# A change to a kernel

A Trainium2 kernel in raw Bass for eight cores. Each change is traced through the code before it is run; then its result is given, and at the end why.

## The inputs

From the reference program:

~~~python
D_MODEL = 1024
BATCH = 1
SEQ = 1024
DEPTH = 1
HY_WIDTH = 768
HY_ORDER = 2
HY_SHORT_CONV = 3
HY_EMB_DIM = 33
HY_FILTER_HIDDEN = 64
HY_FAST_DECAY = 0.3
HY_SLOW_DECAY = 1.5
HY_DECAY_TARGET = 1e-2
HY_MOD_SHIFT = 0.0
HEAD_DIM = 64
HEADS_PER_GROUP = 8
DILATED_GROUPS = ((128, 1), (512, 4), (2048, 16))
N_GROUPS = 3
AT_HEADS = N_GROUPS * HEADS_PER_GROUP
AT_QKV = AT_HEADS * HEAD_DIM
AT_WIDTH = HEADS_PER_GROUP * HEAD_DIM
BAND_BLOCK = 64
NORM_EPS = 1e-6
NEG_INF = -1e30
IN_COLS = 3 * HY_WIDTH + HY_WIDTH + 3 * AT_QKV + AT_WIDTH + 2 * D_MODEL
kernel_name = 'hybrid_hyena_dilated_attn_encoder_block'
_drawn_inputs = setup_inputs
def setup_inputs(seed: int = 0) -> dict:
    key = jax.random.key(seed)
    ks = jax.random.split(key, 20)
    f32 = jnp.float32
    def nrm(k, shape, scale):
        return jax.random.normal(k, shape, f32) * scale
    return {
        'x': nrm(ks[0], (BATCH, SEQ, D_MODEL), 1.0),
        'norm_g': 1.0 + nrm(ks[1], (DEPTH, D_MODEL), 0.05),
        'w_in': nrm(ks[2], (DEPTH, D_MODEL, IN_COLS), D_MODEL ** -0.5),
        'b_in': nrm(ks[3], (DEPTH, IN_COLS), 0.02),
        'conv_w': nrm(ks[4], (DEPTH, HY_SHORT_CONV, 3 * HY_WIDTH), HY_SHORT_CONV ** -0.5),
        'conv_b': nrm(ks[5], (DEPTH, 3 * HY_WIDTH), 0.02),
        'hf_w1': nrm(ks[6], (DEPTH, HY_EMB_DIM, HY_FILTER_HIDDEN), HY_EMB_DIM ** -0.5),
        'hf_b1': nrm(ks[7], (DEPTH, HY_FILTER_HIDDEN), 0.02),
        'hf_w2': nrm(ks[8], (DEPTH, HY_FILTER_HIDDEN, HY_FILTER_HIDDEN), HY_FILTER_HIDDEN ** -0.5),
        'hf_b2': nrm(ks[9], (DEPTH, HY_FILTER_HIDDEN), 0.02),
        'hf_w3': nrm(ks[10], (DEPTH, HY_FILTER_HIDDEN, HY_FILTER_HIDDEN), HY_FILTER_HIDDEN ** -0.5),
        'hf_b3': nrm(ks[11], (DEPTH, HY_FILTER_HIDDEN), 0.02),
        'hf_w4': nrm(ks[12], (DEPTH, HY_FILTER_HIDDEN, HY_ORDER * 2 * HY_WIDTH), 0.02),
        'hf_freq': 1.0 + nrm(ks[13], (DEPTH, HY_FILTER_HIDDEN), 0.05),
        'hy_skip': nrm(ks[14], (DEPTH, HY_ORDER, HY_WIDTH), 0.1),
        'q_norm_g': 1.0 + nrm(ks[15], (DEPTH, HEAD_DIM), 0.05),
        'k_norm_g': 1.0 + nrm(ks[16], (DEPTH, HEAD_DIM), 0.05),
        'w_hy_out': nrm(ks[17], (DEPTH, HY_WIDTH, D_MODEL), HY_WIDTH ** -0.5),
        'w_at_out': nrm(ks[18], (DEPTH, AT_WIDTH, D_MODEL), AT_WIDTH ** -0.5),
        'w_out': nrm(ks[19], (DEPTH, D_MODEL, D_MODEL), D_MODEL ** -0.5),
    }
def setup_inputs(seed=0):
    import zlib
    import numpy as np
    out = dict(_drawn_inputs(seed))
    spreads = {}
    factors = {'hf_b1': 4.566,
     'hf_b2': 4.061,
     'hf_b3': 3.887,
     'q_norm_g': 8.0,
     'k_norm_g': 8.0,
     'hf_freq': 2.681}
    for name, (base, spread) in spreads.items():
        noise = np.random.default_rng([zlib.crc32(name.encode()), seed]).standard_normal(out[name].shape)
        drawn = base * np.exp(spread * noise) if base else spread * noise
        out[name] = jnp.asarray(drawn.astype(out[name].dtype))
    for name, factor in factors.items():
        out[name] = (out[name] * factor).astype(out[name].dtype)
    return out
~~~

## The kernel

This version passes the check below. Parts that the changes do not touch are left out, as marked.

~~~python
from contextlib import ExitStack
import concourse.bass as bass
from concourse import mybir
F32 = mybir.dt.float32
F32R = mybir.dt.float32r
ACT = mybir.ActivationFunctionType
ALU = mybir.AluOpType
CORES = 8
P = 128
D = 1024
S = 1024
KT = D // P
HY = 768
HYT = HY // P
# ... lines 15 to 20 left out
COL_GATE_HY = 3 * HY
COL_QKV = 4 * HY
# ... lines 23 to 38 left out
CH = 128
CHUNKS = HY // CH
# ... lines 41 to 53 left out
class Panels:
# ... lines 55 to 66 left out
    def add_split(self, high, low):
        at = len(self.split)
        self.split.append(tuple(a.take(f"{self.name}_split{at}_{part}", [P, self.ELEMS], F32R)[:] for part, a in (("high", high), ("low", low))))
    def add_raw(self, arena):
        self.raw.append(arena.take(f"{self.name}_raw{len(self.raw)}", [P, self.ELEMS]))
    def load(self, eng, u, free=None):
        b = PANEL_RAWS[u]
        before = [n for n in range(u) if PANEL_RAWS[n] == b]
# ... lines 75 to 80 left out
    def high(self, act, u, free=None):
# ... lines 82 to 91 left out
class OutPanels:
    SLOT = (2, 0, 1, 2, 0, 1, 2, 3, 4)
    AT, HY, OUT = range(0, 2), range(2, 5), range(5, 9)
# ... lines 95 to 101 left out
    def load(self, eng, u):
# ... lines 103 to 105 left out
    def high(self, act, u):
# ... lines 107 to 120 left out
def normalise(nc, ps, keep, arena, over, io):
    xa, xb = keep["xa"], keep["xb"]
    sq, cols_in, cols_p, eps, panels = keep["sq"], keep["cols_in"], keep["cols_p"], keep["eps"], keep["panels"]
# ... lines 124 to 129 left out
    with ExitStack() as ctx:
# ... lines 131 to 136 left out
        with nc.Block() as block:
            @block.sync
            def _(sync):
# ... lines 140 to 143 left out
                for u in range(panels.n_raw):
                    panels.load(sync, u)
# ... lines 146 to 162 left out
            def _(act):
# ... lines 164 to 172 left out
                def high(t):
# ... lines 174 to 179 left out
                for t in range(KT):
# ... lines 181 to 183 left out
                    if t + 1 == KT:
                        panels.high(act, 0)
                    if t >= 1:
                        high(t - 1)
                high(KT - 1)
            @block.vector
            def _(dve):
# ... lines 191 to 193 left out
                def scale(t):
                    dve.wait_ge(rstd_done, t + 1)
                    dve.scalar_tensor_tensor(xt[:, t, :], xt[:, t, :], stat[:, 2, t:t + 1], gain[:], ALU.mult, ALU.mult).then_inc(scaled, 1)
# ... lines 197 to 217 left out
                dve.tensor_scalar(keep["q_gain"][:], keep["q_gain"][:], cols_p[:, ROW_QG:ROW_QG + 1], None, ALU.mult).then_inc(gains_ready, 1)
# ... lines 219 to 239 left out
def hyena_in(nc, ps, keep, arena, later, io, v_tok, x1_tok):
    xa, xb, xe, panels = keep["xa"], keep["xb"], keep["xe"], keep["panels"]
    ident, cols_in, cols_p, h_t, x2g = keep["sq"][:, 0, :], keep["cols_in"], keep["cols_p"], keep["h_t"], keep["x2g"]
# ... lines 243 to 255 left out
    with ExitStack() as ctx:
# ... lines 257 to 264 left out
        with nc.Block() as block:
            @block.sync
            def _(sync):
# ... lines 268 to 275 left out
                for u in range(panels.n_raw, SIDES // 2 + panels.n_raw):
                    panels.load(sync, u)
# ... lines 278 to 359 left out
            def _(act):
# ... lines 361 to 393 left out
                for n in range(SIDES):
                    if n % 2 == 0:
                        u = n // 2 + 1
                        panels.high(act, u, (proj_done, 2 * (u - 1)) if u >= 2 else None)
# ... lines 398 to 409 left out
            def _(dve):
                def taps(n, out, sources, count):
                    tap = [cols_p[:, n + 18 * j:n + 18 * j + 1] for j in range(3)]
                    shift = cols_p[:, ROW_CONV_B + n:ROW_CONV_B + n + 1]
                    dve.tensor_scalar(out, sources[0], tap[0], shift, ALU.mult, ALU.add).then_inc(conv_step, 1)
                    dve.wait_ge(conv_step, count + 1)
                    dve.scalar_tensor_tensor(out, sources[1], tap[1], out, ALU.mult, ALU.add).then_inc(conv_step, 1)
                    dve.wait_ge(conv_step, count + 2)
                    dve.scalar_tensor_tensor(out, sources[2], tap[2], out, ALU.mult, ALU.add).then_inc(conv_done, 1)
                def convolve(n):
# ... lines 420 to 424 left out
                    else:
# ... lines 426 to 429 left out
                        dve.tensor_tensor(before, before, mask[:], ALU.mult).then_inc(conv_step, 1)
                        dve.wait_ge(conv_step, 2 * FULL + 3 * i + 1)
                        taps(n, x2g[:, i, :], [z[:, n % 2, 1 + at:1 + at + P] for at in (LEFT, OWN, RIGHT)], 2 * FULL + 3 * i + 1)
                def mlp_layer(n):
# ... lines 434 to 441 left out
                    next_step(dve.tensor_scalar(arg_x[:], src, cols_p[:, ROW_HF + n:ROW_HF + n + 1], cols_p[:, ROW_HF + 3:ROW_HF + 4],
                                                ALU.add, ALU.mult))
                    next_step(dve.tensor_scalar(turns[:], arg_x[:], INV_2PI, ROUND, ALU.mult, ALU.add))
                    next_step(dve.tensor_scalar(turns[:], turns[:], -ROUND, None, ALU.add))
                    for part in TWO_PI:
                        next_step(dve.scalar_tensor_tensor(arg_x[:], turns[:], -part, arg_x[:], ALU.mult, ALU.add))
                    next_step(dve.tensor_scalar(arg_x[:], arg_x[:], PI_BELOW, -PI_BELOW, ALU.min, ALU.max))
                def scale_tile(i):
# ... lines 450 to 453 left out
                    for h in range(2):
                        x = xt[:, i % 2, 512 * h:512 * h + 512]
                        dve.scalar_tensor_tensor(x, x, stat[:, 2, i:i + 1], gain[h][:], ALU.mult, ALU.mult).then_inc(xe_by_dve, 1)
# ... lines 457 to 496 left out
def in_panels(w):
    out = [columns(w, first, 256) for first in range(0, 3 * HY, 256)]
# ... lines 499 to 502 left out
def own_inputs(nc, ps, keep, arena, later, io, mix):
    xa, xe, panels, ident, cols_p, eps = keep["xa"], keep["xe"], keep["panels"], keep["sq"][:, 0, :], keep["cols_p"], keep["eps"]
    k_t, q_t, val, x2g = keep["k_t"], keep["q_t"], keep["val"], keep["x2g"]
# ... lines 506 to 526 left out
        before = [n for n in range(at) if PANEL_SLOTS[U0 + n] == PANEL_SLOTS[U0 + at]]
# ... lines 528 to 564 left out
    with ExitStack() as ctx:
# ... lines 566 to 577 left out
        with nc.Block() as block:
            @block.sync
            def _(sync):
                for u in range(U0 + panels.n_raw, UNTIL):
                    panels.load(sync, u, (row_full, first_row[LAST_NATURAL + 1]))
# ... lines 583 to 633 left out
            def _(act):
                def split(u):
                    panels.high(act, u, free(u))
# ... lines 637 to 663 left out
            def _(dve):
# ... lines 665 to 687 left out
                def scale(i):
# ... lines 689 to 693 left out
                    dve.tensor_tensor(by_head, by_head, norm[0:w, r % RING, 2, :].unsqueeze(2).to_broadcast([w, HEADS, HD]), ALU.mult).then_inc(normed, 1)
                def turn(r):
                    kind, g = ROW_JOBS[rows[turned_rows[r]][0]]
                    if kind == "q":
                        dve.wait_ge(turned, r + 1)
                        dve.tensor_tensor(q_t[:, :, g, :], ps[:, TURN_BANK + r % 2, :].rearrange("p (a n) -> p a n", a=PAIRS),
                                          keep["q_gain"][:].unsqueeze(2).to_broadcast([P, PAIRS, P]), ALU.mult).then_inc(turn_kept, 1)
                    elif kind == "hy":
                        dve.wait_ge(turned, r + 1)
                        x = x2g[:, 2 * g:2 * g + 2, :]
                        dve.tensor_tensor(x, x, ps[:, TURN_BANK + r % 2, 0:2 * P].rearrange("p (a n) -> p a n", a=2), ALU.mult).then_inc(turn_kept, 1)
# ... lines 705 to 711 left out
class MixInputs:
    def __init__(self, ctx, nc, low, early, io, v_tok, x1_tok):
# ... lines 714 to 726 left out
        self.w4 = low.take("w4_all", [P, 2, HY])
# ... lines 728 to 731 left out
        self.inv_own2 = low.take("inv_own2", [P, 4, P])
# ... lines 733 to 737 left out
        self.own_rows = low.take("own_rows", [P, 4, P])
        self.zero = low.take("zero_taps", [P, 2, 2 * CH])
        assert at_w4 == early[0]
        self.w4z = Arena(nc, early[1], early[1] + 4 * Panels.ELEMS).take("w4_zero", [HD + 1, 2 * HY])
# ... lines 742 to 754 left out
        self.m_parts = [late.take(f"merged_{n}", [P, KT, P], F32R) for n in ("high", "low")]
# ... lines 756 to 764 left out
        last = len(panels.sources)
# ... lines 766 to 773 left out
    def load_first(self, eng, zero_ready):
# ... lines 775 to 780 left out
        eng.dma_start(self.inv_own2[:], self.io["inv_own2"]).then_inc(self.dft_in, 16)
# ... lines 782 to 802 left out
    step("taps", 0, 3)
    step("turn", 2)
    step("filter", 0, 2)
    step("weigh", 1)
    step("filter", 0, 3)
    step("score", 4)
    step("exp", 4)
    step("taps", 1, 0)
    step("turn", 3)
    step("taps", 1, 1)
    step("weigh", 2)
    step("first", 0, 0, 0)
    step("score", 5)
    step("first", 0, 0, 1)
    step("exp", 5)
    step("turn", 4)
    step("spectrum", 0, 0)
    step("spectrum", 0, 1)
    step("weigh", 3)
    step("spectrum", 0, 2)
    step("spectrum", 0, 3)
    step("score", 6)
    step("exp", 6)
    step("spectrum", 0, 4)
    step("spectrum", 0, 5)
    step("turn", 5)
    step("spectrum", 0, 6)
    step("spectrum", 0, 7)
    step("weigh", 4)
    step("filter", 1, 0)
    step("score", 7)
    step("exp", 7)
    step("taps", 1, 2)
    step("turn", 6)
    step("filter", 1, 1)
    step("weigh", 5)
    step("taps", 1, 3)
    step("turn", 7)
    step("filter", 1, 2)
    step("weigh", 6)
    step("filter", 1, 3)
    step("weigh", 7)
    step("gate")
def lead_steps(step):
    step("second", 0, 0, 0)
    step("second", 0, 0, 1)
    step("out")
    step("first", 1, 0, 0)
    step("first", 1, 0, 1)
    step("taps", 2, 0)
    step("inverse", 0, 0)
    step("second", 0, 0, 2)
    step("second", 0, 0, 3)
    step("taps", 2, 1)
    for g in range(4):
        step("spectrum", 1, g)
    step("inverse", 0, 1)
    for g in range(4, 8):
        step("spectrum", 1, g)
def mix_period(step, k):
    c, b, f, e = k, k + 1, k + 2, k + 3
# ... lines 864 to 907 stand in the diff
    of(b, "second", 0, 3)
    of(f, "first", 0, 1)
    if f + 1 == CHUNKS:
# ... lines 911 to 923 stand in the diff
    for g in range(2):
        of(f, "spectrum", g)
    of(c, "second", 1, 2)
    for g in range(2, 4):
        of(f, "spectrum", g)
    of(c, "second", 1, 3)
    if f + 1 == CHUNKS:
        step("high", 0)
# ... lines 932 to 939 stand in the diff
    of(e, "taps", 1)
# ... lines 941 to 946 stand in the diff
        of(f, "spectrum", g)
def end_steps(step):
    step("up", 4, 1)
    for h in range(2):
        step("merge", h)
        step("turn_merged", h)
    for u in OutPanels.OUT:
        step("up", u)
    step("store")
def all_steps(step):
    attention_steps(step)
    lead_steps(step)
    for k in range(CHUNKS + 1):
        mix_period(step, k)
    end_steps(step)
def step_counts():
    order, nth, seen = {}, {}, {}
    def count(*step):
        seen[step[0]] = seen.get(step[0], 0) + 1
        order[step], nth[step] = len(order), seen[step[0]]
    all_steps(count)
    def latest(step, name, *args):
        same = lambda s: s[0] == name and all(a is None or a == b for a, b in zip(args, s[1:]))
        return max([nth[s] for s in order if same(s) and order[s] < order[step]], default=0)
    return nth, latest
WHOLE = [t for t in range(NV) if VALUE_TILES[t][3] == P]
SHORT = [t for t in range(NV) if VALUE_TILES[t][3] < P]
def attend_and_mix(ctx_all, nc, ps, keep, high, mix, io, out_rows, stored, late_gate):
    k_t, q_t, val, at_gate, ident, stat = keep["k_t"], keep["q_t"], keep["val"], keep["at_gate"], keep["sq"][:, 0, :], keep["stat"]
    o_high, o_low = keep["o_parts"]
    sc, og, p_t, p_short, dist = mix.scores, mix.out_gated, mix.p_t, mix.p_short, mix.dist
    h_t, x2g = keep["h_t"], keep["x2g"]
    y_high, y_low = keep["y_parts"]
    dft, inv_own1, inv_own2, spectra, ybuf, filt = mix.dft, mix.inv_own1, mix.inv_own2, mix.spectra, mix.ybuf, mix.filt
    v, x1, dec, w4, w4z, tapped, stage_f, folded = mix.v, mix.x1, mix.dec, mix.w4, mix.w4z, mix.tapped, mix.stage_f, mix.folded
    dft_in, w4_in, zero_in, dec_in, v_in, x1_in = mix.dft_in, mix.w4_in, mix.zero_in, mix.dec_in, mix.v_in, mix.x1_in
    own_rows, zero = mix.own_rows, mix.zero
    at_stage = high.at
    stages = [high.take(f"stage_data_{n}", [P, NJ, 2, CH]) for n in "ab"]
    mids = (mix.mid_a, high.take("data_mid_b", [P, NM, CH]))
    at_mid_t = high.at
    mid_t = high.take("data_mid_t", [P, NM, CH])
    back = high.take("data_back", [P, NJ, 2, CH])
    u = high.take("u_chunk", [P, NJ, CH])
    prods = high.take("products", [P, 2, 4, 2 * CH])
    y_own = high.take("y_own", [P, P])
    panels = OutPanels(ctx_all, nc, io, (mix.at_raw, at_stage), mix.at_split + [at_mid_t, mix.at_late])
    gates, x_own, merged, branch = keep["mix"], mix.x_own, mix.merged, mix.branch
    m_high, m_low = mix.m_parts
    half = lambda t: slice(64 * t, 64 * t + 64)
    m1 = lambda j, h, t: dft[half(t), j, half(h)]
    m2 = lambda kind, c: dft[:, 8 + kind, half(c)]
    i1 = lambda kind, c, side: dft[half(side), 11 + 2 * kind + c, :]
    i2 = lambda j, h, t: dft[half(t), 15 + j, half(h)]
    QUADS = [(t, h, t if h == 0 else 1 - t) for h in range(2) for t in range(2)]
    flat = lambda ap: ap.rearrange("p a c -> p (a c)") if len(ap.shape) == 3 else ap.rearrange("p a b c -> p (a b c)")
# ... lines 1003 to 1008 stand in the diff
    y_count = lambda i: 2 * i + (i + 3) // 4
    with ExitStack() as ctx:
        zero_full, zero_ready, taps_full, row_cleared, taps_ready, folded_ready, f_full, f_kept, k_full, k_kept = sems(
            ctx, nc, "zero_full", "zero_ready", "taps_full", "row_cleared", "taps_ready", "folded_ready", "f_full", "f_kept", "k_full",
            "k_kept")
        sc_full, sc_ready, neg_ready, exp_done, pt_full, pt_kept, pv_done, rden_ready, o_ready, ot_full, ot_high, ot_low = sems(
            ctx, nc, "sc_full", "sc_ready", "neg_ready", "exp_done", "pt_full", "pt_kept", "pv_done", "rden_ready", "o_ready",
            "ot_full", "ot_high", "ot_low")
        [late_ready] = sems(ctx, nc, "late_gate_ready")
        last_gate, gate_full, gate_bias = late_gate
        sent_f = sems(ctx, nc, *[f"sent_f{j}" for j in range(NJ)])
        sent_d = [[sems(ctx, nc, f"sent_{'ab'[o]}{n}_even", f"sent_{'ab'[o]}{n}_odd") for n in range(2)] for o in range(2)]
        back_in = [sems(ctx, nc, f"back_in{n}_even", f"back_in{n}_odd") for n in range(2)]
        d_full, d_kept, x_full, prod_done, y_done, i_full, i_kept, r_full, r_used = sems(
            ctx, nc, "d_full", "d_kept", "x_full", "prod_done", "y_done", "i_full", "i_kept", "r_full", "r_used")
        x_own_in, at_gated, hy_full, branch_ready, merged_ready, m_turned, m_high_done, m_low_done, sum_full, o_added = sems(
            ctx, nc, "x_own_in", "at_gated", "hy_full", "branch_ready", "merged_ready", "m_turned", "m_high_done", "m_low_done", "sum_full", "o_added")
        own_full, own_kept, own_done, y_ready, y_high_done, y_low_done = sems(
            ctx, nc, "own_full", "own_kept", "own_done", "y_ready", "y_high_done", "y_low_done")
        def regroup_class(eng, c, o, n, classes):
            eng.wait_ge(d_kept, nth["first", c, o, n])
            if n == 0 and c:
                eng.wait_ge(x_full, nth["second", c - 1, o, 3])
            for j in range(4 * n, 4 * n + 4):
                if j in classes:
                    eng.dma_start(mids[o][class_rows(j)].rearrange("q m c -> q (m c)"), flat(stages[o][:, j:j + 1])).then_inc(sent_d[o][n][j % 2], 16)
        def regroup_time(eng, c, classes):
            eng.wait_ge(i_kept, 2 * c + 2)
            if c:
                eng.wait_ge(r_full, 2 * c)
            for j in range(NJ):
                if j in classes:
                    eng.dma_start(flat(back[:, j:j + 1]), mid_t[class_rows(j)].rearrange("q m c -> q (m c)")).then_inc(back_in[j // 4][j % 2], 16)
        def regroup_filter(eng, c, n, j):
            eng.wait_ge(f_kept, 4 * c + n + 1)
            if n == 0 and c:
                eng.wait_ge(k_full, 8 * c)
            eng.dma_start(filt[class_rows(j)].rearrange("q m o c -> q (m o c)"), flat(stage_f[:, j])).then_inc(sent_f[j], 16)
        with nc.Block() as block:
            @block.sync
            def _(sync):
                def load_dec_end(c):
                    sync.wait_ge(taps_ready, 4 * c)
                    mix.load_dec(sync, c, 2)
                    mix.load_dec(sync, c, 3)
                def gate():
                    sync.wait_ge(zero_ready, 2 * ZERO_PARTS)
                    mix.load_x1(sync, 0)
                def taps(c, n):
                    if n == 1 and c + 1 < CHUNKS:
                        sync.wait_ge(taps_ready, 4 * c + 2)
                        mix.load_dec(sync, c + 1, 0)
                        mix.load_dec(sync, c + 1, 1)
                def second(c, o, g):
                    if o == 1 and g == 0 and c + 3 < CHUNKS:
                        load_dec_end(c + 3)
                    if o == 1 and g == 1:
                        if c + 1 < CHUNKS:
                            sync.wait_ge(r_used, 2 * c + 2)
                            mix.load_x1(sync, c + 1)
                        if c + 3 < CHUNKS:
# ... lines 1070 to 1084 left out
                def load(u):
                    if u == 0:
                        sync.wait_ge(folded_ready, 2 * 4 * CHUNKS)
                    elif u == 1:
                        for n in range(2):
                            for odd in range(2):
                                sync.wait_ge(sent_d[0][n][odd], 32 * CHUNKS)
                    panels.load(sync, u)
                    if u == 2:
                        sync.wait_ge(taps_ready, 4 * CHUNKS)
                        sync.wait_ge(r_used, 2 * CHUNKS - 2)
# ... lines 1096 to 1102 left out
                do = dict(gate=gate, taps=taps, second=second, first=first, inverse=inverse, filter=filter, spectrum=spectrum, load=load, store=store)
# ... lines 1104 to 1125 left out
            def _(pe):
# ... lines 1127 to 1158 left out
                def zero_taps(o):
# ... lines 1160 to 1162 left out
                    pe.matmul(ps[0:1, 0, :], h_t[0:HD, 0:1], w4z[0:HD, HY * o:HY * o + 512], start=True, stop=True)
                    pe.matmul(ps[0:1, 1, 0:HY - 512], h_t[0:HD, 0:1], w4z[0:HD, HY * o + 512:HY * (o + 1)], start=True, stop=True).then_inc(zero_full, 1)
# ... lines 1165 to 1257 left out
                                last = pe.matmul(out[:, CH:2 * CH], m2(1, r), mids[o][:, 2, :], start=True, stop=True)
                    last.then_inc(x_full, 1)
                def inverse(c, s):
                    pe.wait_ge(y_done, y_count(nth["second", c, 0, 2 * s + 1]))
                    if s:
                        pe.wait_ge(i_kept, 2 * c + s)
                    elif c:
                        pe.wait_ge(d_kept, nth["first", c - 1, 1, 1])
                    else:
                        pe.wait_ge(ot_high, 1)
                        pe.wait_ge(ot_low, 1)
                    for r in range(2):
                        for side in range(2):
                            y = ybuf[half(side), 2 * s:2 * s + 2, r, :]
                            out = ps[:, 6 + side, :]
                            if s or side:
                                last = pe.matmul(out, i1(1, r, side), y, start=(r == 0), stop=(r == 1), skip_group_check=True)
                            else:
                                pe.matmul(out[:, 0:CH], i1(0, r, side), y[:, 0, 0:CH], start=(r == 0), stop=(r == 1), skip_group_check=True)
                                pe.matmul(out[:, CH:2 * CH], i1(1, r, side), y[:, 0, CH:2 * CH], start=False, stop=(r == 1), skip_group_check=True)
                                pe.matmul(out[:, 2 * CH:4 * CH], i1(1, r, side), y[:, 1, :], start=False, stop=(r == 1), skip_group_check=True)
                    last.then_inc(i_full, 1)
                def last_product(c, n):
                    bank = (4, 6)[n]
                    step = ("last", c, n)
                    if n == 0:
                        pe.wait_ge(prod_done, latest(step, "second"))
                        pe.wait_ge(y_ready, latest(step, "own_last"))
                    else:
                        pe.wait_ge(i_kept, latest(step, "inverse"))
                        if c:
                            pe.wait_ge(own_kept, c)
                    for odd in range(2):
                        pe.wait_ge(back_in[n][odd], 32 * (c + 1))
                    for j0 in (4 * n, 4 * n + 2):
                        for h in range(2):
                            for j in (j0, j0 + 1):
                                for t in range(2):
                                    last = pe.matmul(ps[half(1 - t if j % 2 else t), bank + j % 2, (j % 4 // 2) * CH:(j % 4 // 2 + 1) * CH],
                                                     i2(j, h, t), back[half(t), j, h, :], start=(h == 0), stop=(h == 1), skip_group_check=True)
                    last.then_inc(r_full, 1)
                def own(c):
                    by_group = c + 1 == CHUNKS
                    if not by_group:
                        pe.wait_ge(y_done, y_count(nth["second", c, 1, 3]))
                    pe.wait_ge(i_kept, latest(("own", c), "inverse"))
                    pe.wait_ge(d_kept, nth["first", c, 1, 1])
                    for r, g in [(r, g) for g in range(4) for r in range(2)] if by_group else [(r, g) for r in range(2) for g in range(4)]:
                        if by_group and r == 0:
                            pe.wait_ge(y_done, y_count(nth["second", c, 1, g]))
                        for side in range(2):
                            out = ps[32 * g:32 * g + 32, 6 + side, 0:2 * CH]
                            y = ybuf[half(side), g, r, :]
                            if g or side:
                                last = pe.matmul(out, inv_own1[half(side), 2 + r, :], y, start=(r == 0), stop=(r == 1), skip_group_check=True)
                            else:
                                pe.matmul(out[:, 0:CH], inv_own1[half(0), r, :], y[:, 0:CH], start=(r == 0), stop=(r == 1), skip_group_check=True)
                                pe.matmul(out[:, CH:2 * CH], inv_own1[half(0), 2 + r, :], y[:, CH:2 * CH], start=False, stop=(r == 1),
                                          skip_group_check=True)
                    last.then_inc(own_full, 1)
                def own_last(c):
# ... lines 1319 to 1325 stand in the diff
                    parts, bank = ((o_high, o_low), 0) if job is panels.AT else ((y_high, y_low), 2) if job is panels.HY else ((m_high, m_low), 0)
                    tiles = half_of if half_of else range(2)
                    first, end = job[0], job[-1]
                    pe.wait_ge(panels.low_done, u + 1)
                    if u == panels.AT[0]:
# ... lines 1331 to 1336 stand in the diff
                        pe.wait_ge(at_gated, 1)
                    if job is panels.OUT:
                        pe.wait_ge(m_low_done, 1 + (u - first) // 2)
                    for k in tiles:
                        order = [(wp, xp, h) for wp, xp in SPLIT for h in range(2)]
                        if u == end and half_of != (0,) and u != panels.AT[-1]:
                            order.sort(key=lambda x: x[2])
                        for wp, xp, h in order:
                            last = pe.matmul(ps[:, bank + h, :], parts[xp][:, 2 * (u - first) + k, :], panels.part(u, wp)[:, k, h * 512:(h + 1) * 512],
                                             start=(u == first and k == 0 and wp == xp), stop=(u == end and k == 1 and wp == 1))
                            if half_of == (1,) and wp == 1:
                                last.then_inc(hy_full, 1)
                            elif u == panels.OUT[-1] and k == 1 and wp == 1:
                                last.then_inc(sum_full, 1)
                    if half_of != (0,) and u != panels.OUT[-1] and half_of != (1,):
                        last.then_inc(panels.used, 1)
                def turn_merged(h):
                    pe.wait_ge(merged_ready, h + 1)
                    pe.wait_ge(own_kept, CHUNKS)
                    for k in range(4 * h, 4 * h + 4):
                        last = pe.transpose(ps[:, 6 + h, (k % 4) * P:(k % 4 + 1) * P], merged[:, k * P:(k + 1) * P], ident)
                    last.then_inc(m_turned, 1)
                do = dict(up=up, turn_merged=turn_merged, score=score, turn=turn, weigh=weigh, out=out, zero=zero_taps, taps=taps, filter=filter, spectrum=spectrum, first=first,
                          second=second, inverse=inverse, last=last_product, own=own, own_last=own_last)
                all_steps(lambda name, *a: do[name](*a) if name in do else None)
            @block.scalar
            def _(act):
                act.wait_ge(late_ready, 1)
                act.activation(last_gate, last_gate, ACT.Sigmoid)
                def exp(e):
                    act.wait_ge(neg_ready, e + 1)
                    act.activation(sc[:, e % 2, :], sc[:, e % 2, :], ACT.Exp, bias=stat[:, 1, e:e + 1], scale=HEAD_SLOPE ** (e + 1),
                                   accum_out=stat[:, 2, e:e + 1]).then_inc(exp_done, 1)
                def turn(e):
                    act.wait_ge(pt_full, e + 1)
                    if e >= 2:
                        act.wait_ge(pv_done, e - 1)
                    act.activation(p_t[:, e % 2, 0:4, :].rearrange("p a n -> p (a n)"), ps[:, 4, :], ACT.Copy).then_inc(pt_kept, 1)
                    act.activation(p_short[0:64, e % 2].rearrange("p a n -> p (a n)"), ps[0:64, 6, 0:P * len(SHORT)], ACT.Copy).then_inc(pt_kept, 1)
                def out():
                    act.wait_ge(ot_full, 1)
                    act.activation(o_high[:].rearrange("p a n -> p (a n)"), ps[:, 7, :], ACT.Copy).then_inc(ot_high, 1)
                def filter(c, n):
                    at = 4 * c + n
                    act.wait_ge(f_full, at + 1)
                    if c:
                        for j in (2 * n, 2 * n + 1):
                            act.wait_ge(sent_f[j], 16 * c)
                    act.activation(stage_f[:, 2 * n:2 * n + 2].rearrange("p j h o c -> p h j (o c)"),
                                   ps[:, filter_bank(c):filter_bank(c) + 2, :].rearrange("p h (j n) -> p h j n", j=2), ACT.Copy).then_inc(f_kept, 1)
                def spectrum(c, g):
                    act.wait_ge(k_full, 8 * c + g + 1)
                    if c and g % 2 == 0:
                        act.wait_ge(prod_done, nth["second", c - 1, 0, g // 2])
                    if c >= 2:
                        act.wait_ge(prod_done, nth["second", c - 2, 1, g // 2])
                    if c == 1 and g == 0:
                        act.wait_ge(ot_full, 1)
                    act.activation(spectra[:, kept(c), g // 2, :, (g % 2) * CH:(g % 2 + 1) * CH].rearrange("p o r c -> p r o c"),
                                   ps[:, spectrum_bank(c, g), :].rearrange("p (r o c) -> p r o c", r=2, o=2), ACT.Copy).then_inc(k_kept, 1)
                def first(c, o, n):
# ... lines 1398 to 1412 left out
                def own(c):
# ... lines 1414 to 1416 left out
                    act.activation(own_rows[:].rearrange("p (h a) n -> p h (a n)", h=2), ps[:, 6:8, 0:2 * CH], ACT.Copy).then_inc(own_kept, 1)
                def own_last(c):
                    act.wait_ge(y_ready, c + 1)
                    act.activation(y_high[:, c, :], y_own[:], ACT.Copy).then_inc(y_high_done, 1)
                def high(u):
                    if u == 0:
                        act.wait_ge(f_full, 4 * CHUNKS)
                        act.wait_ge(taps_ready, 4 * CHUNKS)
                    elif u == 1:
                        act.wait_ge(k_full, 8 * CHUNKS)
                        for j in range(NJ):
                            act.wait_ge(sent_f[j], 16 * CHUNKS)
                    elif u == 7:
                        act.wait_ge(r_full, 2 * CHUNKS)
                    elif u == 8:
                        act.wait_ge(prod_done, nth["second", CHUNKS - 1, 1, 3])
                    panels.high(act, u)
# ... lines 1434 to 1436 left out
                do = dict(high=high, turn_merged=turn_merged, exp=exp, turn=turn, out=out, filter=filter, spectrum=spectrum, first=first, inverse=inverse, own=own, own_last=own_last)
                all_steps(lambda name, *a: do[name](*a) if name in do else None)
            @block.vector
            def _(dve):
                dve.tensor_tensor(last_gate, gate_full, gate_bias[:], ALU.add).then_inc(late_ready, 1)
                def score(e):
# ... lines 1443 to 1450 left out
                    dve.tensor_scalar(stat[:, 1, e:e + 1], stat[:, 0, e:e + 1], -HEAD_SLOPE ** (e + 1), None, ALU.mult).then_inc(neg_ready, 1)
# ... lines 1452 to 1456 left out
                def gate():
# ... lines 1458 to 1461 left out
                    dve.tensor_tensor(og[:].rearrange("p (e d) -> p e d", d=HD), ps[:, 7, :].rearrange("p (e d) -> p e d", d=HD),
                                      stat[:, 3, :].unsqueeze(2).to_broadcast([P, HEADS, HD]), ALU.mult).then_inc(o_ready, 1)
                    dve.wait_ge(o_ready, 1)
                    dve.tensor_tensor(og[:], og[:], at_gate[:], ALU.mult).then_inc(o_ready, 1)
                def out():
                    dve.wait_ge(ot_high, 1)
                    dve.tensor_tensor(o_low[:].rearrange("p a n -> p (a n)"), ps[:, 7, :], o_high[:].rearrange("p a n -> p (a n)").bitcast(F32),
                                      ALU.subtract).then_inc(ot_low, 1)
                def zero_taps(o):
                    if o == 0:
                        dve.wait_ge(zero_in, 16 * 2)
                    dve.wait_ge(zero_full, o + 1)
                    for i in range(ZERO_PARTS):
                        cols = slice(2 * CH * i, 2 * CH * (i + 1))
                        dve.tensor_tensor(zero[32 * i:32 * i + 1, o], ps[0:1, 0:2, :].rearrange("p a n -> p (a n)")[:, cols],
                                          w4z[HD:HD + 1, HY * o + 2 * CH * i:HY * o + 2 * CH * (i + 1)], ALU.add).then_inc(zero_ready, 1)
                def taps(c, n):
                    at = 4 * c + n
                    dve.wait_ge(dec_in[n], 16 * (c + 1))
                    dve.wait_ge(taps_full, at + 1)
                    if at >= 2:
                        dve.wait_ge(folded_ready, 2 * at - 2)
                    t = tapped[:, n % 2]
                    op = dve.tensor_tensor(t.rearrange("p d j o c -> p (d j) o c"), ps[:, 0:2, :].rearrange("p d (j o c) -> p (d j) o c", j=2, o=2),
                                           dec[:, n].unsqueeze(2).to_broadcast([P, 4, 2, CH]), ALU.mult)
                    if n:
                        op.then_inc(taps_ready, 1)
                    else:
                        op.then_inc(row_cleared, 1)
                        dve.wait_ge(row_cleared, c + 1)
                        if c == 0:
                            dve.wait_ge(zero_ready, 2 * ZERO_PARTS)
                        at_row, at_col = 32 * (c // 2), CH * (c % 2)
                        dve.tensor_copy(t[0:1, 0, 0], zero[at_row:at_row + 1, :, at_col:at_col + CH]).then_inc(taps_ready, 1)
                def second(c, o, g):
                    at = nth["second", c, o, g]
                    spec = spectra[:, (1 + c % 2) if o else 0, g]
                    dve.wait_ge(x_full, at)
                    if g == 0:
                        dve.wait_ge(k_kept, 8 * c + 8)
                    if at > 2:
                        dve.wait_ge(y_done, y_count(at - 2))
                    prod = prods[:, at % 2]
                    dve.tensor_tensor(prod.rearrange("p (x k) n -> p x k n", x=2),
                                      ps[:, 4 + g % 2, :].rearrange("p (x n) -> p x n", x=2).unsqueeze(2).to_broadcast([P, 2, 2, 2 * CH]),
                                      spec.unsqueeze(1).to_broadcast([P, 2, 2, 2 * CH]), ALU.mult).then_inc(prod_done, 1)
                    dve.wait_ge(prod_done, at)
                    if o == 0:
                        dve.wait_ge(own_full, latest(("second", c, o, g), "own"))
                    else:
                        dve.wait_ge(i_full, latest(("second", c, o, g), "inverse", None, g // 2))
                    dve.tensor_tensor(ybuf[:, g, 0], prod[:, 0], prod[:, 3], ALU.subtract).then_inc(y_done, 1)
                    dve.tensor_tensor(ybuf[:, g, 1], prod[:, 1], prod[:, 2], ALU.add).then_inc(y_done, 1)
                    if g == 0:
                        dve.wait_ge(y_done, y_count(at) - 1)
                        dve.tensor_copy(ybuf[0:1, 0, :, 0:CH], prod[0:1, 0:4:3, 0:CH]).then_inc(y_done, 1)
                def last_product(c, n):
                    if n == 0:
                        dve.wait_ge(x1_in, 16 * (c + 1))
                        if c:
                            dve.wait_ge(d_full, nth["first", c - 1, 1, 1])
                    dve.wait_ge(r_full, 2 * c + n + 1)
                    pairs = lambda ap: ap[:, 4 * n:4 * n + 4, :].rearrange("p (a b) c -> p b a c", b=2)
                    bank = (4, 6)[n]
                    dve.tensor_tensor(pairs(u), ps[:, bank:bank + 2, 0:2 * CH].rearrange("p b (a c) -> p b a c", a=2), pairs(x1),
                                      ALU.mult).then_inc(r_used, 1)
                def own_last(c):
# ... lines 1529 to 1535 stand in the diff
                    panels.low(dve, u)
                def gate_at():
                    dve.wait_ge(panels.used, len(panels.AT))
                    dve.wait_ge(x_full, nth["second", CHUNKS - 1, 0, 3])
                    dve.tensor_tensor(merged[:], ps[:, 0:2, :].rearrange("p a n -> p (a n)"), gates[:, D:2 * D], ALU.mult).then_inc(at_gated, 1)
                def merge(h):
                    cols = slice(512 * h, 512 * h + 512)
                    dve.wait_ge(hy_full, h + 1)
                    if h == 0:
                        dve.wait_ge(at_gated, 1)
                        dve.wait_ge(x_own_in, 16)
                    dve.tensor_tensor(branch[:, cols], ps[:, 2 + h, :], gates[:, cols], ALU.mult).then_inc(branch_ready, 1)
                    dve.wait_ge(branch_ready, h + 1)
                    dve.tensor_tensor(merged[:, cols], merged[:, cols], branch[:, cols], ALU.add).then_inc(merged_ready, 1)
                def turn_merged(h):
                    if h == 0:
                        return
                    for n in range(2):
                        tiles = slice(4 * n, 4 * n + 4)
                        dve.wait_ge(m_high_done, n + 1)
                        dve.tensor_tensor(m_low[:, tiles, :].rearrange("p k n -> p (k n)"), ps[:, 6 + n, :],
                                          m_high[:, tiles, :].rearrange("p k n -> p (k n)").bitcast(F32), ALU.subtract).then_inc(m_low_done, 1)
                def store():
                    for h in range(2):
                        cols = slice(512 * h, 512 * h + 512)
                        dve.wait_ge(sum_full, h + 1)
                        dve.tensor_tensor(x_own[:, cols], ps[:, h, :], x_own[:, cols], ALU.add).then_inc(o_added, 1)
                do = dict(low=low, gate_at=gate_at, merge=merge, turn_merged=turn_merged, store=store, score=score, turn=turn, gate=gate, out=out, zero=zero_taps, taps=taps, second=second, last=last_product, own_last=own_last)
                all_steps(lambda name, *a: do[name](*a) if name in do else None)
def program(nc, io, out):
    v_tok = nc.dram_tensor("v_tok_d", (CHUNKS, P, NJ * CH), F32).ap()
    x1_tok = nc.dram_tensor("x1_tok_d", (CHUNKS, P, NJ * CH), F32).ap()
    end = nc.sbuf_usable_end
    end_in = (end - 4 * Panels.ELEMS) // 64 * 64
    with ExitStack() as ctx:
        [stored] = sems(ctx, nc, "stored")
        ps = ctx.enter_context(nc.psum_tensor("psum", [P, 8, 512], F32))
        base = (nc.sbuf_base + 63) // 64 * 64
        kept = Arena(nc, base, end)
        keep = {"sq": kept.take("squares_sb", [P, 2, P]), "cols_in": kept.take("cols_in", [P, NB_IN]),
                "cols_p": kept.take("cols_p", [P, ROWS_P]), "eps": kept.take("eps_sb", [P, 1]),
                "q_gain": kept.take("q_gain", [P, PAIRS]), "stat": kept.take("softmax_stat", [P, 4, HEADS]),
                "x2g": kept.take("x2_gated", [P, HYT, P]), "h_t": kept.take("h_t", [P, S])}
        written_later = kept.at
        keep |= {"o_parts": [kept.take(f"o_{n}", [P, PAIRS, P], F32R) for n in ("high", "low")],
                "y_parts": [kept.take(f"y_{n}", [P, HYT, P], F32R) for n in ("high", "low")]}
        main = Arena(nc, kept.at, end)
        start = main.at
        keep["xa"] = [main.take(f"xa_{n}", [P, KT, NAT_A], F32R) for n in ("high", "low")]
        at_ext = main.at
        keep["xe"] = [main.take(f"xe_{n}", [P, KT, EXT], F32R) for n in ("high", "low")]
        keep["panels"] = Panels(ctx, nc, "win", main, in_panels(io["w_in"]), 2, Arena(nc, end_in, end))
        after = main.at
        keep["xb"] = [main.take(f"xb_{n}", [P, KT, NAT_B], F32R) for n in ("high", "low")]
        normalise(nc, ps, keep, Arena(nc, main.at, end_in), Arena(nc, at_ext, after), io)
        hyena_in(nc, ps, keep, Arena(nc, main.at, end_in), Arena(nc, written_later, start), io, v_tok, x1_tok)
        own = Arena(nc, after, end_in)
        keep["mix"] = own.take("mixing_gates", [P, 2 * D])
        after_gates = own.at
        keep["k_t"] = own.take("keys_t", [P, PAIRS, N_KEYS])
# ... lines 1596 to 1706 left out
def kernel(**inputs):
# ... lines 1708 to 1719 left out
    w4 = given["hf_w4"][0].reshape(HD, 2, 2, HY)
    common["w4_zero"] = w4[:, :, 0].reshape(HD, 2 * HY)
    maps = []
    for core in range(CORES):
# ... lines 1724 to 1730 left out
        args["hf_w4"] = (w4[:, :, ::-1] if back else w4).reshape(HD, 4 * HY)
        args["left_mask"] = np.full((P, 1), 0.0 if r == 0 else 1.0, np.float32)
        args["inv_own1"], args["inv_own2"], args["alibi"] = own1[r], own2[r], distance_table(r)
# ... lines 1734 to 1745 left out
~~~

## The check

Each version is built for the chip and then run in the instruction-level simulator with its race detector on. The run must end, and the outputs must be finite and agree with the reference within bounds. A version can fail by a data race, a semaphore race, a deadlock, NaN or inf, wrong values, a read of memory that it has not written, or a refusal by the build. The simulator fills memory that was never written with NaN and refuses most reads of bytes that still belong to an earlier tile.

## Change 1, to the kernel above

~~~diff
--- before.py
+++ after.py
@@ -864,44 +864,46 @@
     def of(n, name, *args):
         if 0 <= n < CHUNKS:
             step(name, n, *args)
-    of(c - 1, "own_last")
+    if c + 1 < CHUNKS:
+        of(c - 1, "own_last")
     if c + 2 == CHUNKS:
         step("load", 2)
         step("up", 0)
-    if c + 1 == CHUNKS:
-        step("high", 4)
-        step("up", 2)
-        step("low", 4)
     of(f, "filter", 0)
     of(f, "taps", 2)
     of(c, "last", 0)
     of(c, "last", 1)
     if c + 1 == CHUNKS:
-        step("load", 6)
-        step("up", 3)
+        step("low", 2)
+        step("load", 4)
+        of(c - 1, "own_last")
     of(f, "filter", 1)
     of(f, "taps", 3)
     of(c, "first", 1, 0)
     of(c, "first", 1, 1)
     if c + 1 == CHUNKS:
+        step("up", 1)
+        step("high", 3)
+        step("low", 3)
+        step("load", 5)
+        step("up", 2)
+        step("high", 4)
+        step("low", 4)
+        step("load", 6)
+        step("up", 3)
         step("high", 5)
         step("gate_at")
         step("low", 5)
+        step("load", 7)
         step("up", 4, 0)
         step("high", 6)
         step("low", 6)
-        step("load", 7)
     if c + 2 == CHUNKS:
         step("high", 1)
-        step("low", 1)
-        step("load", 3)
     of(f, "filter", 2)
     of(b, "second", 0, 0)
     of(b, "second", 0, 1)
     of(f, "filter", 3)
-    if c + 2 == CHUNKS:
-        step("up", 1)
-        step("high", 2)
     of(f, "first", 0, 0)
     of(b, "inverse", 0)
     of(b, "second", 0, 2)
@@ -911,13 +913,8 @@
         step("load", 0)
     of(e, "taps", 0)
     of(c, "second", 1, 0)
-    if c + 2 == CHUNKS:
-        step("low", 2)
     of(b, "inverse", 1)
     of(c, "second", 1, 1)
-    if c + 2 == CHUNKS:
-        step("load", 4)
-        step("high", 3)
     if c + 1 == CHUNKS:
         step("high", 7)
         step("load", 8)
@@ -932,8 +929,7 @@
         step("low", 0)
         step("load", 1)
     if c + 2 == CHUNKS:
-        step("low", 3)
-        step("load", 5)
+        step("high", 2)
     if c + 1 == CHUNKS:
         step("low", 7)
         step("high", 8)
@@ -941,6 +937,9 @@
     for g in range(4, 6):
         of(f, "spectrum", g)
     of(c, "own")
+    if c + 2 == CHUNKS:
+        step("low", 1)
+        step("load", 3)
     if c + 1 == CHUNKS:
         step("low", 8)
     for g in range(6, 8):
@@ -1003,6 +1002,7 @@
     slots = lambda n: slice(2 * (n % 2), 2 * (n % 2) + 2)
     first_bank = lambda c, o, n: ((0, 2 if c else 0), (4, 6))[o][n]
     filter_bank = lambda c: 2 if c >= 2 else 0
+    own_bank = lambda c: 2 if c + 2 == CHUNKS else 5
     spectrum_bank = lambda c, g: (2 if c else 0) + g % 2
     kept = lambda c: slice(0, 2) if c % 2 == 0 else slice(0, 3, 2)
     nth, latest = step_counts()
@@ -1319,7 +1319,7 @@
                     pe.wait_ge(own_kept, c + 1)
                     pe.wait_ge(prod_done, nth["second", c, 1, 3])
                     for b in range(4):
-                        last = pe.matmul(ps[:, 5, 0:P], own_rows[:, b, :], inv_own2[:, b, :], start=(b == 0), stop=(b == 3))
+                        last = pe.matmul(ps[:, own_bank(c), 0:P], own_rows[:, b, :], inv_own2[:, b, :], start=(b == 0), stop=(b == 3))
                     last.then_inc(own_done, 1)
                 def up(u, *half_of):
                     job = (panels.AT, panels.HY, panels.OUT)[int(u >= panels.HY[0]) + int(u >= panels.OUT[0])]
@@ -1331,6 +1331,8 @@
                         pe.wait_ge(d_kept, nth["first", CHUNKS - 1, 0, 1])
                         pe.wait_ge(k_kept, 8 * CHUNKS)
                         pe.wait_ge(ot_low, 1)
+                    if u == panels.HY[0]:
+                        pe.wait_ge(y_ready, CHUNKS - 1)
                     if job is panels.HY:
                         pe.wait_ge(y_low_done, 2 * (u - first) + tiles[-1] + 1)
                     if u == first and job is panels.OUT:
@@ -1529,7 +1531,7 @@
                     dve.wait_ge(own_done, c + 1)
                     if c:
                         dve.wait_ge(y_low_done, c)
-                    dve.tensor_tensor(y_own[:], ps[:, 5, 0:P], x2g[:, c, :], ALU.mult).then_inc(y_ready, 1)
+                    dve.tensor_tensor(y_own[:], ps[:, own_bank(c), 0:P], x2g[:, c, :], ALU.mult).then_inc(y_ready, 1)
                     dve.wait_ge(y_high_done, c + 1)
                     dve.tensor_tensor(y_low[:, c, :], y_own[:], y_high[:, c, :].bitcast(F32), ALU.subtract).then_inc(y_low_done, 1)
                 def low(u):
~~~

### Trace

1. The diff, hunk by hunk.
 - Start of `mix_period`: `of(c - 1, "own_last")` goes under `if c + 1 < CHUNKS`. The panel steps at the start of period 5 go, and a second `own_last` call is added after the two `last` steps under `if c + 1 == CHUNKS`.
 - The period-5 block after `first` becomes a long run of `up`, `high`, `low`, `load` for panels 1 to 7. Period 4 loses `low 1`, `load 3`, `up 1` and `high 2` from its early part.
 - Middle of the period: `low 2`, `load 4`, `high 3` leave period 4.
 - Late in the period: `low 3`, `load 5` become `high 2`. After `own`, period 4 gains `low 1`, `load 3`.
 - A new `own_bank(c)` gives PSUM bank 2 for c = 4 and bank 5 otherwise. The `own_last` matmul (PE) and its DVE read use it.
 - `up` gains `pe.wait_ge(y_ready, CHUNKS - 1)` for u = 2.

2. Trips of the period loop. CHUNKS = HY // CH = 768 // 128 = 6. `for k in range(CHUNKS + 1)` gives k = 0 to 6, with c = k. `of(n, ...)` issues a step only for 0 <= n < 6.

3. Which `own_last` steps exist now?
 - k = 0: 1 < 6, but n = -1, so none.
 - k = 1 to 4: c + 1 is 2 to 5, so `own_last` 0, 1, 2, 3 are issued.
 - k = 5: 6 < 6 is false. The later block with `c + 1 == CHUNKS` issues `own_last(4)`.
 - k = 6: 7 < 6 is false and 7 == 6 is false, so neither call runs. Before the change, the unconditional call at k = 6 issued `own_last(5)`.
 Is `own_last(5)` issued elsewhere? `end_steps` has `up`, `merge`, `turn_merged` and `store` only. `attention_steps` as printed from its middle on, and `lead_steps`, have no such step. The printed remainder of `mix_period`, joined with the hunks, has no other `own_last`. The head of the attention list is left out, but it precedes `("own", 5)`, whose data that step would need. Every engine walks the same `all_steps`, so PE, ACT and DVE all lack `own_last(5)`.

4. What waits on it?
 - DVE `own_last` ends with `dve.tensor_tensor(y_low[:, c, :], ...).then_inc(y_low_done, 1)`, one increment per chunk. With c = 0 to 4, `y_low_done` reaches 5.
 - PE `up(u, *half_of)` for a HY panel has `pe.wait_ge(y_low_done, 2 * (u - first) + tiles[-1] + 1)`, with HY = range(2, 5), so first = 2.
 - up(2): tiles 0, 1 gives 0 + 1 + 1 = 2. up(3): 2 + 1 + 1 = 4. up(4, 0): tiles (0,) gives 4 + 0 + 1 = 5. All are reachable.
 - up(4, 1), the first step of `end_steps`: 4 + 1 + 1 = 6. The count stops at 5.
 No other printed line increments `y_low_done`, and `own_last` is its producer by name and use. PE therefore never issues the matmuls that increment `hy_full`, so DVE `merge` stays on `dve.wait_ge(hy_full, 1)` and the run never ends.

5. Could something else fail sooner? Bank 2 for `own_last(4)`: the last users of bank 2 before it are `filter` and `spectrum` of chunk 5 and `first(5, 0, 1)`, all in period 3 where f = 5. The matmul waits `prod_done` for `second(4, 1, 3)`. DVE reached that after `second(5, 0, *)`, whose g = 0 waits `k_kept` 48, so the spectrum copies out of bank 2 are done. That product also follows x_full of chunk 5, which needs its `mids`, filled by regroup DMAs that wait `d_kept`; so `first(5, 0, 1)` has been copied out too. Closed.

6. Bank 2 after `own_last(4)`: does `up(2)`, which writes banks 2 and 3, overwrite it before the DVE read? `up(2)` comes later on PE and waits `y_ready` 5. `y_ready` rises once per `own_last` on DVE's read of the bank, so 5 means chunk 4's read has completed. The Trainium skill's PSUM page makes a same-bank access by two engines an error, and this wait keeps them apart. Closed.

7. Bank 5 at c = 5: `last(5, 0)` writes banks 4 and 5. Its `y_ready` wait is `latest(step, "own_last")`, now 4, since `own_last(4)` follows it in the order. The last bank-5 reader of that kind is `own_last(3)`, which is the fourth. Chunk 4 uses bank 2 and does not disturb the `last` products in bank 5. Closed.

8. Does the panel order block earlier? SLOT = (2, 0, 1, 2, 0, 1, 2, 3, 4), with two raw buffers passed. The bodies of `OutPanels.load` and `high` are left out, so the order is what can be checked.
 - Split slots: panel 3 reuses slot 2 after panel 0; `up 0` stands in period 4. Panel 4 reuses slot 0 after panel 1; `up 1` precedes `high 4`. Panel 5 reuses slot 1 after panel 2; `up 2` precedes `high 5`. Panel 6 reuses slot 2 after panel 3; `up 3` precedes `high 6`.
 - Raw buffers, if alternated: `load 3` follows `low 1`, `load 4` follows `low 2`, `load 5` follows `low 3`, `load 6` follows `low 4`, `load 7` follows `low 5`. Then `load 8` comes after `low 6`.
 - Each `up` stands after its panel's `low`.
 No backward dependency shows here.

9. The added sequence in period 5 against the other engines: `gate_at` on DVE waits `panels.used` >= 2, given by `up 0` and `up 1`, both earlier on PE. `up(2)` needs `y_ready` 5 from `own_last(4)`, which precedes it on PE, ACT and DVE alike. DVE's `low(2)` before `own_last(4)` needs `high 2`, placed late in period 4 on ACT. None of these closes a cycle.

10. `own_rows`: `own_last(4)` reads the rows kept by `own(4)`. `own(5)` stands later in period 5, after that read on PE; the ACT waits before its overwrite are left out, and nothing printed makes the order worse. The step counts also still build: no printed `nth[...]` uses an `own_last` key, and `latest` takes a default of 0, so the missing step raises no lookup error.

11. Weighing. The operands stay legal: `own_bank` only changes a PSUM bank index in an fp32 matmul output and a DVE operand. The bank-2 move is ordered on both sides. The fault met on every schedule is the lost `own_last(5)`: PE reaches `up(4, 1)` needing `y_low_done` 6 while only five increments exist. The missing values of `y_high` and `y_low` for chunk 5 are never read, because this wait comes before their matmuls. The forecast is a deadlock at the start of `end_steps`, with PE stuck on `y_low_done` and DVE on `hy_full`.

Verdict before the run: it deadlocks (chance of passing: 2 in 100).

### Result

The version deadlocked.

~~~text
DeadlockException: Deadlock detected!
simulate(): machine quiescent with 19 timeline(s) still parked — deadlock:
  Core 0: PE is stuck at I-6370 (Matmult, kernel.py:1347): y_low_done (Sem253) is 5 and must be >= 6. Everything found on this core that adds to it has run; DVE I-7524 (TensorTensor, kernel.py:1536) is the last in program order.
  Core 0: DVE is stuck at I-7573 (EventSemaphore, just before kernel.py:1549): hy_full (Sem240) is 0 and must be >= 1. PE I-6372 (Matmult, kernel.py:1347) would add 1, but comes 2 instructions after I-6370
~~~

## Trying a fix

Steps 3 and 4 of the trace found this fault. PE at kernel.py:1347 holds y_low_done 5 of the 6 that `up(4, 1)` needs; DVE's hy_full is 0 of 1. A repair must restore `own_last(5)` in period 6 while period 5 keeps its later call.

~~~diff
--- before.py
+++ after.py
@@ -865,5 +865,5 @@
         if 0 <= n < CHUNKS:
             step(name, n, *args)
-    if c + 1 < CHUNKS:
+    if c + 1 != CHUNKS:
         of(c - 1, "own_last")
     if c + 2 == CHUNKS:
~~~

With `c + 1 != CHUNKS`, periods 1 to 4 issue chunks 0 to 3, the later call issues chunk 4, and period 6 issues chunk 5 before `end_steps`. That makes six increments of y_low_done. Chunk 5 keeps bank 5 and its waits on own_kept and prod_done, as in the passing kernel. The failing run already got through the reordered panels up to this wait. A race or wrong values from the moved steps, hidden by the deadlock, remain the smaller risk. Chance of passing: 90 in 100.

The patched version passed the check.

The run confirms that chunk 5's `own_last` was the missing step and that the rest of change 1 passes with it; the patched version was not run on a chip. The patch cures the fault and gives up no part of the change. "A repair must restore `own_last(5)` in period 6" is too strict: a step at the head of `end_steps` would also precede `up(4, 1)`. No hunk was tested alone.

## Why change 1 failed

The deciding rule comes from the code's own counts: the steps issued over all trips must supply the largest count that a later wait asks for. Before the change, the call at the head of `mix_period` had no condition, so the drain trip k = 6 supplied the last chunk. A chip would be harmed too: the Trainium skill's page on debugging hangs lists an unsatisfiable semaphore wait among the causes of a hang (not run on a chip).

The trace in hindsight. The forecast was right, by the right cause. Steps 3 and 4 decided it and hold. The result settles that the left-out head of the attention list holds no further `own_last`. It also shows that PE and DVE came as far as `up(4, 1)` and `merge`, so nothing before them blocked those two engines. Step 8 rested on left-out bodies of `OutPanels` and on an "if alternated" guess about the raw buffers, and step 10 in part on unprinted ACT waits. The patched version keeps the bank 2 move and the panel order and passes, which fits the closings of steps 5 to 9.

To carry over. When a step that increments a semaphore is put under a condition on the loop index, list the trips one by one, the drain trip after the last chunk included, and compare the increments that the issued steps supply with the largest count that any later wait demands.
